# A change to a kernel

A Trainium2 kernel in Tile for eight cores. Each change is traced through the code before it is run; then its result is given, and at the end why.

## The inputs

From the reference program:

~~~python
D_MODEL = 1024
BATCH = 1
SEQ = 1024
DEPTH = 1
HEAD_DIM = 64
ATTN_HEADS = 8
ATTN_KV_HEADS = 2
ATTN_GROUP = ATTN_HEADS // ATTN_KV_HEADS
RET_HEADS = 8
ATTN_WIDTH = ATTN_HEADS * HEAD_DIM
KV_WIDTH = ATTN_KV_HEADS * HEAD_DIM
RET_WIDTH = RET_HEADS * HEAD_DIM
MIX_WIDTH = ATTN_WIDTH + RET_WIDTH
IN_PROJ = ATTN_WIDTH + 2 * KV_WIDTH + 4 * RET_WIDTH
WINDOW = 128
BLOCK = 128
RET_CHUNK = 128
ROPE_THETA = 10000.0
D_FF = -(-8 * D_MODEL // (3 * 256)) * 256
EPS = 1e-6
NEG_INF = -1e30
kernel_name = "hymba_swa_retention_encoder_block"
_drawn_inputs = setup_float32
def setup_float32(seed: int = 0) -> dict:
    key = jax.random.key(0)
    ks = jax.random.split(key, 16)
    f32 = jnp.float32
    nrm = lambda k, shape, fan_in: jax.random.normal(k, shape, f32) * fan_in ** -0.5
    base_decay = np.log(1.0 - 2.0 ** (-5.0 - np.arange(RET_HEADS))).astype(np.float32)
    base_decay = jnp.asarray(base_decay)[None, :]
    return {
        "x": jax.random.normal(ks[0], (BATCH, SEQ, D_MODEL), f32),
        "attn_norm_w": 1.0 + 0.02 * jax.random.normal(ks[1], (DEPTH, D_MODEL), f32),
        "w_in": nrm(ks[2], (DEPTH, D_MODEL, IN_PROJ), D_MODEL),
        "q_norm_w": 1.0 + 0.02 * jax.random.normal(ks[3], (DEPTH, HEAD_DIM), f32),
        "k_norm_w": 1.0 + 0.02 * jax.random.normal(ks[4], (DEPTH, HEAD_DIM), f32),
        "attn_sink": 0.5 * jax.random.normal(ks[5], (DEPTH, ATTN_HEADS), f32),
        "ret_log_decay_fwd": base_decay * (1.0 + 0.05 * jax.random.normal(ks[6], (DEPTH, RET_HEADS), f32)),
        "ret_log_decay_bwd": base_decay * (1.0 + 0.05 * jax.random.normal(ks[7], (DEPTH, RET_HEADS), f32)),
        "ret_norm_w": 1.0 + 0.02 * jax.random.normal(ks[8], (DEPTH, RET_WIDTH), f32),
        "w_out": nrm(ks[9], (DEPTH, MIX_WIDTH, D_MODEL), MIX_WIDTH),
        "ffn_norm_w": 1.0 + 0.02 * jax.random.normal(ks[10], (DEPTH, D_MODEL), f32),
        "w_gate": nrm(ks[11], (DEPTH, D_MODEL, D_FF), D_MODEL),
        "w_up": nrm(ks[12], (DEPTH, D_MODEL, D_FF), D_MODEL),
        "w_down": nrm(ks[13], (DEPTH, D_FF, D_MODEL), D_FF),
    }
def setup_float32(seed=0):
    import zlib
    import numpy as np
    out = dict(_drawn_inputs(seed))
    spreads = {}
    factors = {'attn_norm_w': 2.84,
     'q_norm_w': 8.0,
     'k_norm_w': 8.0,
     'attn_sink': 8.0,
     'ret_norm_w': 6.842,
     'ffn_norm_w': 4.222}
    for name, (base, spread) in spreads.items():
        noise = np.random.default_rng([zlib.crc32(name.encode()), seed]).standard_normal(out[name].shape)
        drawn = base * np.exp(spread * noise) if base else spread * noise
        out[name] = __import__('jax').numpy.asarray(drawn.astype(out[name].dtype))
    for name, factor in factors.items():
        out[name] = (out[name] * factor).astype(out[name].dtype)
    return out
def setup_inputs():
    return {k: jnp.asarray(v).astype(jnp.bfloat16) for k, v in setup_float32(0).items()}
~~~

## The kernel

This version passes the check below. Parts that the changes do not touch are left out, as marked.

~~~python
from contextlib import ExitStack
import numpy as np
import ml_dtypes
from concourse import bass, mybir
from concourse.libnrt import PhysicalAddress, get_dma_mask_from_physical, logical_to_physical_core_id
BF = mybir.dt.bfloat16
F32 = mybir.dt.float32
ALL = [list(range(8))]
ACTF = mybir.ActivationFunctionType
OP = mybir.AluOpType
AX = mybir.AxisListType
EPS = 1e-6
# ... lines 13 to 20 left out
C_E1D, C_E2D, C_EX = 0, 128, 256
C_T = 384
C_ROPE = 420
C_MASK = C_ROPE + 512
C_N = C_MASK + 768
def _tables():
# ... lines 27 to 30 left out
    for c in range(8):
# ... lines 32 to 63 left out
        halo = [2 * q - 1, 2 * q + 2]
# ... lines 65 to 80 left out
def _peers(arm):
    base = arm.logical - arm.logical % 8
    return arm.logical % 8, [logical_to_physical_core_id(base + r, arm.node_id_4, trn_type="TRN2") for r in range(8)]
def _mask(ph, src, dst):
    return 0xFFFF if src == dst else get_dma_mask_from_physical(ph[src], ph[dst])
def _send(cc, ph, rank, to, src, dst, sem):
    pa = PhysicalAddress.from_phys(ph[to])
    cc.remote_dma_fused([bass.RemoteDMATransfer(
        dma_engine_mask=_mask(ph, rank, to), srcs=[src],
        dsts=[bass.Dst(dst, rid=pa.rid, pnc=pa.pnc, write_sem=sem.sem)])])
def swap_with_sibling(tc, cc, r, dst, src):
    for arm in tc.SwitchCoreId([mybir.EngineType.Pool], n=256):
# ... lines 93 to 107 stand in the diff
    btab = nc.inline_tensor(bt_np, name="btab")
    ftab = nc.inline_tensor(ft_np.reshape(8, 128, 256), name="ftab")
    itab = nc.inline_tensor(np.eye(128).astype(ml_dtypes.bfloat16), name="itab")
    x, out = ins["x"], outs[0]
    def after(a, b):
        tc.add_manual_dep(a.ins, b.ins.name, mybir.DependencyInfo(
            mybir.DependencyClass.Sync, mybir.DependencyReason.DATA), reason="load pacing")
    with tc.sbuf_pool(name="sb", bufs=1) as sb, tc.sbuf_pool(name="wk", bufs=2) as wk, \
            tc.psum_pool(name="ps", bufs=1) as ps, ExitStack() as stack:
        def mm(nm="mm"):
            return ps.tile([128, 512], F32, name="mm", tag="mm", bufs=6)
        def tp():
            return ps.tile([128, 1024], BF, name="tp", tag="tp", bufs=2)
        nrow = sb.tile([16, 128], BF, name="nrow")
        idn_t = sb.tile([128, 128], BF, name="idn")
# ... lines 123 to 127 left out
        ff = sb.tile([128, 2, 2, 64], F32, name="ff")
        dec = sb.tile([128, 3, 4], BF, name="dec")
        tb = sb.tile([128, C_N], BF, name="tb")
        wkv = sb.tile([128, 8, 512], BF, name="wkv", tag="wkv")
        qkw = sb.tile([128, 2, 64], BF, name="qkw")
        wq = sb.tile([128, 8, 512], BF, name="wq", tag="wq")
        wrg = sb.tile([128, 8, 256], BF, name="wrg", tag="wrg")
        rnw = sb.tile([128, 4, 64], BF, name="rnw")
        idn = idn_t[:]
        def ld(out, in_):
            nc.sync.dma_start(out=out, in_=in_)
        ld(xx[:, 0, :], x[0, 0:128, :])
        ld(idn_t[:], itab[:, :])
        ld(xx[:, 1, :], x[0, 128:256, :])
        ld(nrow[0:8, :], ins["attn_norm_w"][0].rearrange("(k p) -> k p", p=128))
        pid = nc.partition_id()
        par = pid % 2
        oth = 1 - par
        nc.scalar.dma_start(out=wak[:, :, 0:64], in_=w_in[:, :, bass.ds(512 + par * 64, 64)])
# ... lines 147 to 162 stand in the diff
        ld(wrg[:], w_in[:, :, bass.ds(2304 + par * 256, 256)])
        ld(tb[:, C_MASK:C_N], tsrc[:, C_MASK:C_N])
        ld(dec[:, 2, :], ins["attn_sink"][0:1, bass.ds(par * 4, 4)].to_broadcast([128, 4]))
        ld(rnw[:].rearrange("p a b -> p (a b)"), ins["ret_norm_w"][0:1, bass.ds(par * 256, 256)].to_broadcast([128, 256]))
        ld(nrow[8:16, :], ins["ffn_norm_w"][0].rearrange("(k p) -> k p", p=128))
        xsel = [xx[:, 0, :], xx[:, 1, :]]
        w_out = ins["w_out"][0]
        wo = [sb.tile([128, 4, 1024], BF, name=f"wo{i}", tag=f"wo{i}") for i in range(2)]
# ... lines 171 to 178 left out
        def load_wo(dep):
            for i, pr in enumerate((par, oth)):
                for hf in range(2):
                    pace(nc.sync.dma_start(out=wo[i][:, 2 * hf:2 * hf + 2, :],
                                           in_=w_out[bass.ds(512 * hf + pr * 256, 256), :].rearrange("(c p) f -> p c f", p=128)), dep)
        GU = [(0, 3), (3, 6), (6, 9), (9, 11)]
        def load_gu(i, dep):
            a, b = GU[i]
            for k in (0, 4):
                for w, nm in ((wg, "w_gate"), (wu, "w_up")):
                    pace(nc.sync.dma_start(out=w[:, k:k + 4, a * 128:b * 128],
                                           in_=ins[nm][0].rearrange("(k p) c -> p k c", p=128)[:, k:k + 4, a * 128:b * 128]), dep)
        def load_wd(dep):
            wd = [None] * 11
            j = 0
            for tag, n in (("wkv", 4), ("wak", 1), ("wq", 4), ("wrg", 2)):
                w = sb.tile([128, n, 1024], BF, name="wd" + tag, tag=tag)
                for a in range(0, n, 2):
                    b = min(n, a + 2)
                    pace(nc.sync.dma_start(out=w[:, a:b, :], in_=ins["w_down"][0, (j + a) * 128:(j + b) * 128, :].rearrange("(k p) c -> p k c", p=128)), dep)
                for i in range(n):
                    wd[j + i] = w[:, i, :]
                j += n
            return wd
        mhalf = sb.tile([128, 16], F32, name="mhalf")
# ... lines 204 to 217 stand in the diff
        wr = sb.tile([128, 2, 2, 2, 64], F32, name="wr")
        def rope_table(eng, i):
            for t in range(2):
                eng.tensor_tensor(out=wr[:, t, i, 0, :], in0=ff[:, t, 0, :], in1=qkw[:, i, :], op=OP.mult)
                eng.tensor_tensor(out=wr[:, t, i, 1, :].rearrange("p (a b) -> p a b", a=2),
                                  in0=ff[:, t, 1, :].rearrange("p (a b) -> p a b", a=2),
                                  in1=qkw[:, i, :].rearrange("p (a b) -> p a b", a=2)[:, ::-1, :], op=OP.mult)
# ... lines 225 to 233 left out
        xT = []
        ss = sb.tile([128, 2], F32, name="ss")
        ms = sb.tile([128, 2], F32, name="ms")
        def bank():
            return ps.tile([128, 1024], BF, name="mmb", tag="mm", bufs=6)
        def x_square(t):
            sq = wk.tile([128, 1024], BF, name="sq", bufs=1)
            nc.scalar.activation(sq[:], xsel[t], ACTF.Square, accum_out=ss[:, t:t + 1])
        x_square(0)
        for t in range(2):
            pa, pb = tp(), bank()
            for k in range(8):
                dst = pa[:, k * 128:(k + 1) * 128] if k < 5 else pb[:, (k - 5) * 128:(k - 4) * 128]
                nc.tensor.transpose(dst, xsel[t][:, k * 128:(k + 1) * 128], idn)
            xo = sb.tile([128, 8, 128], BF, name=f"xT{t}")
            nc.vector.tensor_tensor(out=xo[:, 0:5, :], in0=pa[:, 0:640].rearrange("p (k n) -> p k n", k=5),
                                    in1=nw[:, 0:5].unsqueeze(2).to_broadcast([128, 5, 128]), op=OP.mult)
            for k in (5, 6, 7):
                nc.scalar.activation(xo[:, k, :], pb[:, (k - 5) * 128:(k - 4) * 128], ACTF.Copy, scale=nw[:, k:k + 1])
# ... lines 253 to 271 stand in the diff
        def ea_ops(h):
            nc.scalar.activation(ea[:, h, :], tb[:, C_E1D:C_E1D + 128], ACTF.Copy, scale=L[:, 0, h:h + 1])
            nc.vector.scalar_tensor_tensor(out=ea[:, h, :], in0=tb[:, C_E2D:C_E2D + 128], scalar=L[:, 1, h:h + 1], in1=ea[:, h, :], op0=OP.mult, op1=OP.add)
        def proj(t, w, n):
            p_ = mm()
            for k in range(8):
                nc.tensor.matmul(p_[:, 0:n], lhsT=xT[t][:, k, :], rhs=w[:, k, 0:n], start=k == 0, stop=k == 7)
            return p_
        v4 = lambda a: a.rearrange("p h (a b) -> p h a b", a=2)
        def rope(src, cos, sin, H, dt, nm):
            t1 = wk.tile([128, H, 64], dt, name=nm + "a")
            t2 = wk.tile([128, H, 64], dt, name=nm + "b")
            nc.vector.tensor_tensor(out=t1[:], in0=src, in1=cos.unsqueeze(1).to_broadcast([128, H, 64]), op=OP.mult)
            nc.vector.tensor_tensor(out=v4(t2[:]), in0=v4(src)[:, :, ::-1, :],
                                    in1=sin.rearrange("p (a b) -> p a b", a=2).unsqueeze(1).to_broadcast([128, H, 2, 32]), op=OP.mult)
            return t1, t2
        rope_table(nc.vector, 1)
        pak = [proj(t, wak, 128) for t in range(2)]
# ... lines 290 to 295 left out
        r2 = sb.tile([128, 2], F32, name="r2")
        rsqrt(r2[:], ms[:], 2)
        ep2 = sb.tile([128, 2], F32, name="ep2")
        nc.vector.tensor_scalar_mul(ep2[:], ms[:], EPS)
        rx = [r2[:, t:t + 1] for t in range(2)]
        epsx = [ep2[:, t:t + 1] for t in range(2)]
        kss = sb.tile([128, 2], F32, name="kss")
        kms = sb.tile([128, 2], F32, name="kms")
        ks = []
        for t in range(2):
# ... lines 306 to 331 stand in the diff
            c = C_ROPE + t * 256 + 128
            t1, t2 = rope(krv[:, 0], tb[:, c:c + 64], tb[:, c + 64:c + 128], 4, BF, "rk")
            k2 = sb.tile([128, 4, 64], BF, name=f"rk{t}")
            nc.vector.tensor_tensor(out=k2[:], in0=t1[:], in1=t2[:], op=OP.add)
# ... lines 336 to 409 stand in the diff
            th = wk.tile([128, 256], BF, name="rgt")
            nc.scalar.activation(th[:], prg[t][:, 0:256], ACTF.Tanh, scale=hr2[:, t:t + 1])
            nc.scalar.activation(z[:], prg[t][:, 0:256], ACTF.Copy, scale=hr2[:, t:t + 1])
            pend.append((z, th))
        def gate_pool(t):
            z, th = pend[t]
            zw = wk.tile([128, 256], BF, name="rgw")
            nc.gpsimd.tensor_tensor(out=zw[:], in0=z[:], in1=rnw[:].rearrange("p a b -> p (a b)"), op=OP.mult)
            s_ = sb.tile([128, 4, 64], BF, name=f"sg{t}")
            s2_ = s_[:].rearrange("p a b -> p (a b)")
# ... lines 420 to 445 stand in the diff
            qxi[t] = qx
        rows = lambda h: slice((h % 2) * 64, (h % 2) * 64 + 64)
        def ret_scores(t):
            s2 = [mm(), mm()]
            for h in range(4):
                nc.tensor.matmul(s2[h % 2][:, (h // 2) * 128:(h // 2) * 128 + 128], lhsT=rkT[t][rows(h), h // 2, :], rhs=rqT[t][rows(h), h, :], start=True, stop=True)
            sd = sb.tile([128, 4, 128], BF, name=f"sd{t}")
            for a in range(2):
# ... lines 454 to 482 stand in the diff
            msk, mraw = st
            cm = C_MASK + t * 384
            for h in hs:
                mk = wk.tile([128, 384], F32, name="mk", tag="mk", bufs=6)
                nc.vector.tensor_tensor_reduce(out=mk[:], in0=s4[h][:, 0:384], in1=tb[:, cm:cm + 384], scale=sc[t][:, h:h + 1], scalar=NEG,
                                               op0=OP.add, op1=OP.max, accum_out=mraw[:, h:h + 1])
                msk.append(mk)
            return st
        def attn_shift(t, mraw):
            nm_ = sb.tile([128, 4], F32, name=f"nm{t}")
            nc.vector.scalar_tensor_tensor(out=nm_[:], in0=mraw[:], scalar=-1.0, in1=nsink[:], op0=OP.mult, op1=OP.min)
# ... lines 494 to 527 stand in the diff
            den = sb.tile([128, 4], F32, name=f"den{t}")
            nc.vector.tensor_tensor(out=den[:], in0=ov[:, :, 64], in1=es[:], op=OP.add)
            rd = sb.tile([128, 4], F32, name=f"rd{t}")
            nc.vector.reciprocal(rd[:], den[:])
            nc.vector.tensor_tensor(out=y[:, 0:4, :], in0=ov[:, :, 0:64], in1=rd[:].unsqueeze(2).to_broadcast([128, 4, 64]), op=OP.mult)
# ... lines 533 to 538 left out
        def ret_sq(t, o_):
            sq = wk.tile([128, 4, 64], F32, name="osq", tag="f256", bufs=4)
            nc.scalar.activation(sq[:], h4(o_[:, 0:256]), ACTF.Square)
            return sq
        def ret_norm2(items):
# ... lines 544 to 549 left out
            def rest():
              res = {}
              for t, o_, sq in items:
                og = wk.tile([128, 4, 64], F32, name="og", tag="f256", bufs=4)
                nc.vector.tensor_tensor(out=og[:], in0=h4(o_[:, 0:256]), in1=sg[t][:], op=OP.mult)
                res[t] = (og, rr[:, t])
              return res
            return rest
        def ret_out(t, st, y):
            og, rr = st
            nc.vector.tensor_tensor(out=y[:, 4:8, :], in0=og[:], in1=rr.unsqueeze(2).to_broadcast([128, 4, 64]), op=OP.mult)
        ys = [sb.tile([128, 8, 64], BF, name=f"y{t}") for t in range(2)]
        yTs = [sb.tile([128, 4, 128], BF, name=f"yT{t}") for t in range(2)]
        def y_tr(t, part, eng):
            pt = tp()
# ... lines 565 to 567 left out
            dst = yTs[t][:, 2 * part:2 * part + 2, :]
# ... lines 569 to 577 left out
        def ret_norm(t, o_, sq):
            oss = sb.tile([128, 4], F32, name=f"oss{t}")
            rr = sb.tile([128, 4], F32, name=f"rr{t}")
            nc.vector.tensor_reduce(out=oss[:], in_=sq[:], axis=AX.X, op=OP.add)
            nc.vector.tensor_scalar(out=oss[:], in0=oss[:], scalar1=1.0 / 64, scalar2=EPS, op0=OP.mult, op1=OP.add)
            rsqrt(rr[:], oss[:], 4)
            return rr
        def ret_gate(t, o_):
# ... lines 586 to 601 stand in the diff
                sq = wk.tile([128, 1024], BF, name="sq", bufs=1)
                nc.scalar.activation(sq[:, a:b], hb[:, t, a:b], ACTF.Square, accum_out=hs[:, t, i:i + 1])
            nc.vector.tensor_reduce(out=hm[:, t:t + 1], in_=hs[:, t], axis=AX.X, op=OP.add)
            nc.vector.tensor_scalar(out=hm[:, t:t + 1], in0=hm[:, t:t + 1], scalar1=1.0 / 1024, scalar2=EPS, op0=OP.mult, op1=OP.add)
            rsqrt(hr[:, t:t + 1], hm[:, t:t + 1], 1)
# ... lines 607 to 621 left out
        def ffn_mm(t, js):
            p_ = mm()
            for i, j in enumerate(js):
                for g, w in enumerate((wg, wu)):
                    for k in range(8):
                        last = nc.tensor.matmul(p_[:, (2 * g + i) * 128:(2 * g + i) * 128 + 128], lhsT=w[:, k, j * 128:(j + 1) * 128],
                                                rhs=mT[:, t, k, :], start=k == 0, stop=k == 7)
            return p_, js, last
        def ffn_act(t, st):
            p_, js, _ = st
            n = len(js) * 128
            th = wk.tile([128, 256], F32, name="th")
            nc.scalar.activation(th[:, 0:n], p_[:, 0:n], ACTF.Tanh, scale=0.5)
            ga = wk.tile([128, 256], F32, name="ga")
            nc.vector.scalar_tensor_tensor(out=ga[:, 0:n], in0=th[:, 0:n], scalar=1.0, in1=p_[:, 0:n], op0=OP.add, op1=OP.mult)
            nc.vector.scalar_tensor_tensor(out=actT[:, js[0]:js[0] + len(js), t, :], in0=ga[:, 0:n].rearrange("p (j n) -> p j n", n=128), scalar=0.5,
# ... lines 638 to 723 stand in the diff
        def down(i, t):
            a, b = PIECES[i]
            p_ = mm()
            for j in range(11):
                nc.tensor.matmul(p_[:, 0:b - a], lhsT=actT[:, j, bass.ds(t, 1), :].rearrange("p o n -> p (o n)"), rhs=wd[j][:, a:b], start=j == 0, stop=j == 10)
            return p_
        def sib_part(i):
# ... lines 731 to 733 left out
            swap_with_sibling(tc, cc, cc.sems[i], drs[i][:], dss[i][:])
        def own_part(i):
# ... lines 736 to 742 left out
            gather_to_first(tc, cc, cc.sems[4 + i], gats[i], fin[:])
# ... lines 744 to 753 left out
~~~

## The check

Each version is built for the chip and then run in the instruction-level simulator with its race detector on. The run must end, and the outputs must be finite and agree with the reference within bounds. A version can fail by a data race, a semaphore race, a deadlock, NaN or inf, wrong values, a read of memory that it has not written, or a refusal by the build. The simulator fills memory that was never written with NaN and refuses most reads of bytes that still belong to an earlier tile. Tile gives a tile its slot at its first write; tiles of one tag take their slots in the order in which the code first writes them, while other ready work may be reordered; a deadlock over slots is found when the kernel is built.

## Change 1, to the kernel above

~~~diff
--- before.py
+++ after.py
@@ -93,15 +93,20 @@
         rank, ph = _peers(arm)
         _send(cc, ph, rank, rank ^ 1, src, dst, r)
     cc.wait_inc(r, 16, acquire=[dst])
+def _count(ph, dst, srcs):
+    return sum(bin(_mask(ph, k, dst)).count("1") for k in srcs)
+def exchange(tc, cc, r, dst, moves):
+    for arm in tc.SwitchCoreId([mybir.EngineType.Pool], n=256):
+        rank, ph = _peers(arm)
+        for d, o, i in moves:
+            _send(cc, ph, rank, (rank + d) % 8, i, o, r)
+        cc.wait_inc(r, _count(ph, rank, [(rank - d) % 8 for d, _, _ in moves]), acquire=dst)
 def gather_to_first(tc, cc, r, dst, src):
     for arm in tc.SwitchCoreId([mybir.EngineType.Pool], n=256):
         rank, ph = _peers(arm)
         _send(cc, ph, rank, 0, src, dst[:, rank, :], r)
         if rank == 0:
-            cc.wait_inc(r, sum(bin(_mask(ph, k, 0)).count("1") for k in range(8)), acquire=[dst])
-def all_gather(cc, r, dst, src):
-    cc.remote_dma_broadcast_einops(dst, src, remote_sem=r, repeat="R p f -> S p R f")
-    cc.wait_inc(r, 16, acquire=[dst])
+            cc.wait_inc(r, _count(ph, 0, range(8)), acquire=[dst])
 def kernel(tc, ins, outs):
     nc = tc.nc
     bt_np, ft_np = _tables()
@@ -147,16 +152,15 @@
         nc.scalar.dma_start(out=wak[:, :, 64:128], in_=w_in[:, :, bass.ds(640 + par * 64, 64)])
         nc.scalar.preload_act_table_set("exp_and_others")
         tsrc = btab[bass.ds(pid, 1)].rearrange("o p c -> p (o c)")
-        for i, k in enumerate((0, 4)):
+        for k in (0, 4):
             ld(wkv[:, k:k + 4, 0:256], w_in[:, k:k + 4, bass.ds(1280 + par * 256, 256)])
             ld(wkv[:, k:k + 4, 256:512], w_in[:, k:k + 4, bass.ds(1792 + par * 256, 256)])
-            if i == 0:
-                ld(ff[:].rearrange("p a b c -> p (a b c)"), ftab[bass.ds(pid, 1)].rearrange("o p c -> p (o c)"))
-                ld(qkw[:, 0, :], ins["q_norm_w"][0:1, :].to_broadcast([128, 64]))
-                ld(qkw[:, 1, :], ins["k_norm_w"][0:1, :].to_broadcast([128, 64]))
-                ld(dec[:, 0, :], ins["ret_log_decay_fwd"][0:1, bass.ds(par * 4, 4)].to_broadcast([128, 4]))
-                ld(dec[:, 1, :], ins["ret_log_decay_bwd"][0:1, bass.ds(par * 4, 4)].to_broadcast([128, 4]))
-                ld(tb[:, 0:C_MASK], tsrc[:, 0:C_MASK])
+        ld(ff[:].rearrange("p a b c -> p (a b c)"), ftab[bass.ds(pid, 1)].rearrange("o p c -> p (o c)"))
+        ld(qkw[:, 1, :], ins["k_norm_w"][0:1, :].to_broadcast([128, 64]))
+        ld(dec[:, 0, :], ins["ret_log_decay_fwd"][0:1, bass.ds(par * 4, 4)].to_broadcast([128, 4]))
+        ld(dec[:, 1, :], ins["ret_log_decay_bwd"][0:1, bass.ds(par * 4, 4)].to_broadcast([128, 4]))
+        ld(tb[:, 0:C_MASK], tsrc[:, 0:C_MASK])
+        ld(qkw[:, 0, :], ins["q_norm_w"][0:1, :].to_broadcast([128, 64]))
         for k in (0, 4):
             ld(wq[:, k:k + 4, 0:256], w_in[:, k:k + 4, bass.ds(par * 256, 256)])
             ld(wq[:, k:k + 4, 256:512], w_in[:, k:k + 4, bass.ds(768 + par * 256, 256)])
@@ -204,14 +208,14 @@
         nc.vector.memset(mhalf[:], -0.5)
         def rsqrt(dst, src, n):
             nc.gpsimd.tensor_tensor(out=dst, in0=src, in1=mhalf[:, 0:n], op=OP.pow)
-        ex = sb.tile([128, 388], BF, name="ex")
+        ex = sb.tile([128, 2, 194], BF, name="ex")
         exf = sb.tile([128, 256], BF, name="exf")
-        agk = sb.tile([128, 8, 388], BF, name="agk", tag="agk")
-        agf = sb.tile([128, 8, 256], BF, name="agf")
-        nc.gpsimd.memset(ex[:, 256:388], 1.0)
+        halo = [sb.tile([128, 194], BF, name=f"halo{t}") for t in range(2)]
+        rinp = sb.tile([128, 3, 256], BF, name="rinp")
+        nc.gpsimd.memset(ex[:, :, 192:194], 1.0)
         yTr = [sb.tile([128, 4, 128], BF, name=f"yTr{t}") for t in range(2)]
         mT = sb.tile([128, 2, 8, 128], BF, name="mT")
-        cc = stack.enter_context(tc.collective(replica_groups=ALL, sems=4, shared_outs=[agk[:], agf[:], yTr[0][:], yTr[1][:]]))
+        cc = stack.enter_context(tc.collective(replica_groups=ALL, sems=4, shared_outs=[halo[0][:], halo[1][:], rinp[:], yTr[0][:], yTr[1][:]]))
         stack.enter_context(tc.manual_schedule(engines={mybir.EngineType.PE, mybir.EngineType.DVE, mybir.EngineType.Activation, mybir.EngineType.Pool}))
         bc = lambda i: g9[:, i, :].unsqueeze(2).to_broadcast([128, 4, 64])
         h4 = lambda a: a.rearrange("p (h d) -> p h d", h=4)
@@ -253,19 +257,12 @@
             xT.append(xo)
         x_square(1)
         L = sb.tile([128, 2, 4], F32, name="L")
-        nc.vector.scalar_tensor_tensor(out=L[:], in0=dec[:, 0:2, :], scalar=-1.0, in1=dec[:, 0:2, :], op0=OP.mult, op1=OP.min)
         nsink = sb.tile([128, 4], F32, name="nsink")
         e9 = sb.tile([128, 9, 4], F32, name="e9")
         e9b = sb.tile([128, 9, 4], F32, name="e9b")
-        T = lambda i: tb[:, C_T + 9 * i:C_T + 9 * i + 9].unsqueeze(2).to_broadcast([128, 9, 4])
         g9 = sb.tile([128, 9, 4], F32, name="g9")
         lr = sb.tile([128, 2, 4], F32, name="lr")
-        nc.vector.tensor_tensor(out=e9[:], in0=T(0), in1=L[:, 0, :].unsqueeze(1).to_broadcast([128, 9, 4]), op=OP.mult)
-        nc.vector.tensor_tensor(out=e9b[:], in0=T(1), in1=L[:, 1, :].unsqueeze(1).to_broadcast([128, 9, 4]), op=OP.mult)
-        nc.vector.tensor_tensor(out=lr[:], in0=L[:], in1=tb[:, C_T + 27:C_T + 29].unsqueeze(2).to_broadcast([128, 2, 4]), op=OP.mult)
-        nc.vector.tensor_tensor(out=e9[:], in0=e9[:], in1=e9b[:], op=OP.add)
-        nc.vector.tensor_tensor(out=lr[:, 0, :], in0=lr[:, 0, :], in1=lr[:, 1, :], op=OP.add)
-        nc.vector.tensor_tensor(out=e9[:], in0=e9[:], in1=T(2), op=OP.add)
+        T = lambda i: tb[:, C_T + 9 * i:C_T + 9 * i + 9].unsqueeze(2).to_broadcast([128, 9, 4])
         DT = sb.tile([128, 4, 128], F32, name="DT")
         XI = sb.tile([128, 4, 128], BF, name="XI")
         ea = sb.tile([128, 4, 128], F32, name="ea")
@@ -306,26 +303,34 @@
             sq = wk.tile([128, 64], F32, name="ksq")
             nc.scalar.activation(sq[:], pak[t][:, 0:64], ACTF.Square, accum_out=kss[:, t:t + 1])
         for t in range(2):
-            nc.scalar.activation(ex[:, 256 + 66 * t:320 + 66 * t], pak[t][:, 64:128], ACTF.Copy, scale=rx[t])
+            t1, t2 = rope(pak[t][:, 0:64].unsqueeze(1), wr[:, t, 1, 0, :], wr[:, t, 1, 1, :], 1, F32, "ak")
+            k_ = wk.tile([128, 64], F32, name="ks")
+            nc.vector.tensor_tensor(out=k_[:], in0=t1[:, 0, :], in1=t2[:, 0, :], op=OP.add)
+            ks.append(k_)
         for t in range(2):
             nc.vector.tensor_scalar(out=kms[:, t:t + 1], in0=kss[:, t:t + 1], scalar1=1.0 / 64, scalar2=epsx[t], op0=OP.mult, op1=OP.add)
         fk = sb.tile([128, 2], F32, name="fk")
         rsqrt(fk[:], kms[:], 2)
         for t in range(2):
-            t1, t2 = rope(pak[t][:, 0:64].unsqueeze(1), wr[:, t, 1, 0, :], wr[:, t, 1, 1, :], 1, F32, "ak")
-            k_ = wk.tile([128, 64], F32, name="ks")
-            nc.vector.tensor_tensor(out=k_[:], in0=t1[:, 0, :], in1=t2[:, 0, :], op=OP.add)
-            ks.append(k_)
-        nc.scalar.activation(g9[:], e9[:], ACTF.Exp)
-        for h in range(4):
-            ea_ops(h)
+            nc.scalar.activation(ex[:, t, 128:192], pak[t][:, 64:128], ACTF.Copy, scale=rx[t])
+        nc.vector.scalar_tensor_tensor(out=L[:], in0=dec[:, 0:2, :], scalar=-1.0, in1=dec[:, 0:2, :], op0=OP.mult, op1=OP.min)
+        nc.vector.tensor_tensor(out=e9[:], in0=T(0), in1=L[:, 0, :].unsqueeze(1).to_broadcast([128, 9, 4]), op=OP.mult)
+        nc.vector.tensor_tensor(out=e9b[:], in0=T(1), in1=L[:, 1, :].unsqueeze(1).to_broadcast([128, 9, 4]), op=OP.mult)
+        nc.vector.tensor_tensor(out=lr[:], in0=L[:], in1=tb[:, C_T + 27:C_T + 29].unsqueeze(2).to_broadcast([128, 2, 4]), op=OP.mult)
+        nc.vector.tensor_tensor(out=e9[:], in0=e9[:], in1=e9b[:], op=OP.add)
+        nc.vector.tensor_tensor(out=lr[:, 0, :], in0=lr[:, 0, :], in1=lr[:, 1, :], op=OP.add)
+        nc.vector.tensor_tensor(out=e9[:], in0=e9[:], in1=T(2), op=OP.add)
         kds = []
         for t in range(2):
             kd = wk.tile([128, 2, 64], BF, name="kd")
             nc.vector.tensor_scalar(out=kd[:], in0=ks[t][:].unsqueeze(1).to_broadcast([128, 2, 64]), scalar1=fk[:, t:t + 1], scalar2=None, op0=OP.mult)
             kds.append(kd)
+        nc.scalar.activation(g9[:], e9[:], ACTF.Exp)
+        rope_table(nc.gpsimd, 0)
         rk, rv, kzs = [], [], []
-        pq = []
+        kps = tp()
+        for t in range(2):
+            nc.tensor.transpose(kps[:, t * 128:(t + 1) * 128], kds[t][:].rearrange("p a d -> p (a d)"), idn)
         def ret_keys(t):
             krv = sb.tile([128, 2, 4, 64], BF, name=f"krv{t}")
             nc.scalar.activation(krv[:], pkv[t][:].rearrange("p (a h d) -> p a h d", a=2, h=4), ACTF.Copy, scale=rx[t])
@@ -336,74 +341,91 @@
             kz = sb.tile([128, 4, 2, 64], BF, name=f"kz{t}")
             for a, eng in ((1, nc.gpsimd), (0, nc.vector)):
                 eng.tensor_tensor(out=kz[:, :, a, :], in0=k2[:], in1=g9[:, a, :].unsqueeze(2).to_broadcast([128, 4, 64]), op=OP.mult)
-            for h in (2 * t, 2 * t + 1):
-                nc.scalar.activation(XI[:, h, :], tb[:, C_EX:C_EX + 128], ACTF.Exp, scale=lr[:, 0, h:h + 1])
             rk.append(k2); rv.append(krv[:, 1]); kzs.append(kz)
+        def xi_ops(h):
+            nc.scalar.activation(XI[:, h, :], tb[:, C_EX:C_EX + 128], ACTF.Exp, scale=lr[:, 0, h:h + 1])
+        nc.vector.tensor_copy(ex[:, :, 0:128], kps[:, 0:256].rearrange("p (t n) -> p t n", t=2))
+        exchange(tc, cc, cc.sems[0], [halo[0][:], halo[1][:]], [(2, halo[0][:], ex[:, 1, :]), (6, halo[1][:], ex[:, 0, :])])
         ret_keys(0)
-        pq.append(proj(0, wq, 512))
-        kps = tp()
+        ret_keys(1)
+        ep64 = sb.tile([128, 2], F32, name="ep64")
+        nc.vector.tensor_scalar_mul(ep64[:], ep2[:], 64.0)
+        hr2 = sb.tile([128, 2], F32, name="hr2")
+        nc.vector.tensor_scalar_mul(hr2[:], r2[:], 0.5)
+        for h in range(4):
+            ea_ops(h)
+        pq = [proj(0, wq, 512), mm()]
+        aqT, rqT, rkT, qxi, sc, sg = [], [], [], [None, None], [None, None], []
+        qss = sb.tile([128, 2, 4], F32, name="qss")
+        qms = sb.tile([128, 2, 4], F32, name="qms")
+        prg, qas, qds = [], [], []
+        def pq1(ks_):
+            for k in ks_:
+                nc.tensor.matmul(pq[1][:], lhsT=xT[1][:, k, :], rhs=wq[:, k, :], start=k == 0, stop=k == 7)
+        def q_square(t, src):
+            for h in range(4):
+                sq = wk.tile([128, 64], F32, name="qsq")
+                nc.scalar.activation(sq[:], src[:, h], ACTF.Square, accum_out=qss[:, t, h:h + 1])
+        def q_scale(t):
+            nc.vector.tensor_scalar(out=qms[:, t], in0=qss[:, t], scalar1=1.0, scalar2=ep64[:, t:t + 1], op0=OP.mult, op1=OP.add)
+            fq = sb.tile([128, 4], F32, name=f"fq{t}")
+            rsqrt(fq[:], qms[:, t], 4)
+            sc[t] = fq
+        def q_rope(t, src):
+            t1, t2 = rope(src, wr[:, t, 0, 0, :], wr[:, t, 0, 1, :], 4, F32, "aq")
+            qa = wk.tile([128, 4, 64], BF, name="qa")
+            nc.vector.tensor_tensor(out=qa[:], in0=t1[:], in1=t2[:], op=OP.add)
+            qas.append(qa)
+        def rq_rope(t, qr):
+            c = C_ROPE + t * 256
+            t1, t2 = rope(qr, tb[:, c:c + 64], tb[:, c + 64:c + 128], 4, BF, "rq")
+            qd = wk.tile([128, 4, 2, 64], BF, name="qd")
+            nc.vector.tensor_tensor(out=qd[:], in0=t1[:].unsqueeze(2).to_broadcast([128, 4, 2, 64]),
+                                    in1=t2[:].unsqueeze(2).to_broadcast([128, 4, 2, 64]), op=OP.add)
+            qds.append(qd)
+        big = [sb.tile([128, 8, 128], BF, name=f"qkT{t}") for t in range(2)]
+        def aq_transposes(t):
+            pt = tp()
+            for j in range(2):
+                nc.tensor.transpose(pt[:, j * 128:(j + 1) * 128], qas[t][:, 2 * j:2 * j + 2, :].rearrange("p a d -> p (a d)"), idn)
+            nc.scalar.activation(big[t][:, 0:2, :], pt[:, 0:256].rearrange("p (k n) -> p k n", k=2), ACTF.Copy)
+            aqT.append(big[t][:, 0:2, :])
+        def r_transposes(t):
+            pt = tp()
+            for j in range(2):
+                nc.tensor.transpose(pt[:, j * 128:128 + j * 128], rk[t][:, 2 * j:2 * j + 2, :].rearrange("p a d -> p (a d)"), idn)
+            for h in range(4):
+                nc.tensor.transpose(pt[:, 256 + h * 128:384 + h * 128], qds[t][:, h, :, :].rearrange("p a d -> p (a d)"), idn)
+            nc.scalar.activation(big[t][:, 2:8, :], pt[:, 0:768].rearrange("p (k n) -> p k n", k=6), ACTF.Copy)
+            rkT.append(big[t][:, 2:4, :]); rqT.append(big[t][:, 4:8, :])
+        kvp = ps.tile([128, 2, 4, 64], F32, name="kvp", tag="mm", bufs=6)
+        pq1(range(4))
         for t in range(2):
-            nc.tensor.transpose(kps[:, t * 128:(t + 1) * 128], kds[t][:].rearrange("p a d -> p (a d)"), idn)
-        nc.vector.tensor_copy(ex[:, 0:256], kps[:, 0:256])
-        rope_table(nc.gpsimd, 0)
-        all_gather(cc, cc.sems[0], agk[:], ex[:])
-        ret_keys(1)
-        pq.append(proj(1, wq, 512))
-        kvp = ps.tile([128, 2, 4, 64], F32, name="kvp", tag="mm", bufs=6)
-        def kv_state(t):
             for h in range(4):
                 nc.tensor.matmul(kvp[:, t, h, :], lhsT=kzs[t][:, h, :, :].rearrange("p a d -> p (a d)"), rhs=rv[t][:, h, :], start=True, stop=True)
-        kv_state(0)
-        kv_state(1)
+        av0 = h4(pq[0][:, 0:256])
+        q_rope(0, av0)
+        q_square(0, av0)
+        qr0 = wk.tile([128, 4, 64], BF, name="qr")
+        nc.scalar.activation(qr0[:], h4(pq[0][:, 256:512]), ACTF.Copy, scale=rx[0])
+        q_scale(0)
         f1 = sb.tile([128, 4, 64], F32, name="f1")
         f2 = sb.tile([128, 4, 64], F32, name="f2")
         kv = sb.tile([128, 2, 4, 64], F32, name="kv")
         nc.vector.tensor_tensor(out=f1[:], in0=kvp[:, 0], in1=bc(3), op=OP.mult)
         nc.vector.tensor_tensor(out=f2[:], in0=kvp[:, 1], in1=bc(4), op=OP.mult)
-        nc.vector.tensor_tensor(out=h4(exf[:]), in0=f1[:], in1=f2[:], op=OP.add)
-        all_gather(cc, cc.sems[3], agf[:], exf[:])
-        prg = []
-        halo = [None, None]
-        slots = [(pid + 6) % 8, (pid + 2) % 8]
-        for t in range(2):
-            o = 1 - t
-            hk = sb.tile([128, 194], BF, name=f"halo{t}")
-            hc = nc.gpsimd.tensor_copy(hk[:, 0:128], agk[:, bass.ds(slots[t], 1), o * 128:(o + 1) * 128].rearrange("p o c -> p (o c)"))
-            nc.gpsimd.tensor_copy(hk[:, 128:194], agk[:, bass.ds(slots[t], 1), 256 + o * 66:322 + o * 66].rearrange("p o c -> p (o c)"))
-            halo[t] = hk
-        load_wo(hc)
-        load_gu(0, hc)
-        ep64 = sb.tile([128, 2], F32, name="ep64")
-        nc.vector.tensor_scalar_mul(ep64[:], ep2[:], 64.0)
-        hr2 = sb.tile([128, 2], F32, name="hr2")
-        nc.vector.tensor_scalar_mul(hr2[:], r2[:], 0.5)
-        aqT, rqT, rkT, qxi, sc, sg = [], [], [], [None, None], [], []
-        qss = sb.tile([128, 2, 4], F32, name="qss")
-        qms = sb.tile([128, 2, 4], F32, name="qms")
-        st = []
-        for t in range(2):
-            av = h4(pq[t][:, 0:256])
-            qr = wk.tile([128, 4, 64], BF, name="qr")
-            for h in range(4):
-                sq = wk.tile([128, 64], F32, name="qsq")
-                nc.scalar.activation(sq[:], av[:, h], ACTF.Square, accum_out=qss[:, t, h:h + 1])
-            nc.scalar.activation(qr[:], h4(pq[t][:, 256:512]), ACTF.Copy, scale=rx[t])
-            if t == 0:
-                nc.scalar.activation(DT[:], ea[:], ACTF.Exp)
-                nc.scalar.activation(kv[:], kvp[:], ACTF.Copy)
-            t1, t2 = rope(av, wr[:, t, 0, 0, :], wr[:, t, 0, 1, :], 4, F32, "aq")
-            qa = wk.tile([128, 4, 64], BF, name="qa")
-            nc.vector.tensor_tensor(out=qa[:], in0=t1[:], in1=t2[:], op=OP.add)
-            nc.vector.tensor_scalar(out=qms[:, t], in0=qss[:, t], scalar1=1.0, scalar2=ep64[:, t:t + 1], op0=OP.mult, op1=OP.add)
-            fq = sb.tile([128, 4], F32, name=f"fq{t}")
-            rsqrt(fq[:], qms[:, t], 4)
-            sc.append(fq)
-            c = C_ROPE + t * 256
-            t1, t2 = rope(qr[:], tb[:, c:c + 64], tb[:, c + 64:c + 128], 4, BF, "rq")
-            qd = wk.tile([128, 4, 2, 64], BF, name="qd")
-            nc.vector.tensor_tensor(out=qd[:], in0=t1[:].unsqueeze(2).to_broadcast([128, 4, 2, 64]),
-                                    in1=t2[:].unsqueeze(2).to_broadcast([128, 4, 2, 64]), op=OP.add)
-            st.append((qa, qd))
+        exfo = nc.vector.tensor_tensor(out=h4(exf[:]), in0=f1[:], in1=f2[:], op=OP.add)
+        exchange(tc, cc, cc.sems[3], [rinp[:]], [(2 * k, rinp[:, 3 - k, :], exf[:]) for k in (1, 2, 3)])
+        load_wo(exfo)
+        aq_transposes(0)
+        pq1(range(4, 8))
+        aq1 = sb.tile([128, 512], F32, name="aq1")
+        rq_rope(0, qr0[:])
+        xi_ops(0)
+        xi_ops(1)
+        nc.scalar.activation(aq1[:], pq[1][:], ACTF.Copy)
+        nc.scalar.activation(kv[:], kvp[:], ACTF.Copy)
+        nc.vector.tensor_scalar_mul(nsink[:], dec[:, 2, :], -1.0)
         pend = []
         def gate(t):
             z = wk.tile([128, 256], BF, name="rgz")
@@ -420,26 +442,6 @@
             nc.gpsimd.tensor_tensor(out=s2_, in0=th[:], in1=zw[:], op=OP.mult)
             nc.gpsimd.tensor_tensor(out=s2_, in0=s2_, in1=zw[:], op=OP.add)
             sg.append(s_)
-        def q_transposes(t):
-            qa, qd = st[t]
-            pt = tp()
-            for j in range(2):
-                nc.tensor.transpose(pt[:, j * 128:(j + 1) * 128], qa[:, 2 * j:2 * j + 2, :].rearrange("p a d -> p (a d)"), idn)
-            big = sb.tile([128, 8, 128], BF, name=f"qkT{t}", tag=f"qkT{t}")
-            nc.scalar.activation(big[:, 0:2, :], pt[:, 0:256].rearrange("p (k n) -> p k n", k=2), ACTF.Copy)
-            for j in range(2):
-                nc.tensor.transpose(pt[:, 256 + j * 128:384 + j * 128], rk[t][:, 2 * j:2 * j + 2, :].rearrange("p a d -> p (a d)"), idn)
-            for h in range(4):
-                nc.tensor.transpose(pt[:, 512 + h * 128:640 + h * 128], qd[:, h, :, :].rearrange("p a d -> p (a d)"), idn)
-            nc.scalar.activation(big[:, 2:8, :], pt[:, 256:1024].rearrange("p (k n) -> p k n", k=6), ACTF.Copy)
-            aqT.append(big[:, 0:2, :]); rkT.append(big[:, 2:4, :]); rqT.append(big[:, 4:8, :])
-        prg.append(proj(0, wrg, 256))
-        q_transposes(0)
-        prg.append(proj(1, wrg, 256))
-        gate(0)
-        gate(1)
-        q_transposes(1)
-        nc.vector.tensor_scalar_mul(nsink[:], dec[:, 2, :], -1.0)
         def mk_qxi(t):
             qx = sb.tile([128, 4, 128], BF, name=f"qxi{t}")
             nc.vector.tensor_tensor(out=qx[:], in0=rqT[t], in1=XI[:], op=OP.mult)
@@ -454,29 +456,26 @@
                 nc.vector.tensor_tensor(out=sd[:].rearrange("p (j a) n -> p a j n", a=2)[:, a], in0=h4(s2[a][:])[:, 0:2],
                                         in1=DT[:].rearrange("p (j a) n -> p a j n", a=2)[:, a], op=OP.mult)
             return sd
-        def qk_local(t):
+        def qk(t):
             s4 = [mm() for h in range(4)]
             for h in range(4):
-                nc.tensor.matmul(s4[h][:, 0:256], lhsT=aqT[t][rows(h), h // 2, :], rhs=ex[rows(h), 0:256], start=True, stop=True)
-            return s4
-        def qk_halo(t, s4):
+                nc.tensor.matmul(s4[h][:, 0:256].rearrange("p (t n) -> p t n", t=2), lhsT=aqT[t][rows(h), h // 2, :], rhs=ex[rows(h), :, 0:128], start=True, stop=True)
             for h in range(4):
                 nc.tensor.matmul(s4[h][:, 256:384], lhsT=aqT[t][rows(h), h // 2, :], rhs=halo[t][rows(h), 0:128], start=True, stop=True)
+            return s4
         rin = sb.tile([128, 4, 64], F32, name="rin")
-        for k in range(1, 4):
-            src = agf[:, bass.ds((pid + 2 * k) % 8, 1), :].rearrange("p o (h d) -> p (o h) d", h=4)
-            if k == 1:
-                nc.gpsimd.tensor_tensor(out=rin[:], in0=src, in1=bc(5), op=OP.mult)
-            else:
-                tmp = wk.tile([128, 4, 64], F32, name="rtmp", tag="f256", bufs=4)
-                nc.gpsimd.tensor_tensor(out=tmp[:], in0=src, in1=bc(4 + k), op=OP.mult)
-                nc.gpsimd.tensor_tensor(out=rin[:], in0=rin[:], in1=tmp[:], op=OP.add)
         grin = sb.tile([128, 4, 64], F32, name="grin")
-        gin = nc.gpsimd.tensor_tensor(out=grin[:], in0=rin[:], in1=bc(2), op=OP.mult)
         St = [sb.tile([128, 4, 64], BF, name=f"St{t}") for t in range(2)]
         A, B = slice(0, 64), slice(64, 128)
-        gate_pool(0)
-        gate_pool(1)
+        def states_in():
+            for k in range(3):
+                for h in range(4):
+                    src = rinp[:, k, h * 64:h * 64 + 64]
+                    if k == 0:
+                        nc.vector.tensor_scalar(out=rin[:, h, :], in0=src, scalar1=g9[:, 5, h:h + 1], scalar2=None, op0=OP.mult)
+                    else:
+                        nc.vector.scalar_tensor_tensor(out=rin[:, h, :], in0=src, scalar=g9[:, 5 + k, h:h + 1], in1=rin[:, h, :], op0=OP.mult, op1=OP.add)
+            nc.gpsimd.tensor_tensor(out=grin[:], in0=rin[:], in1=bc(2), op=OP.mult)
         def attn_max(t, s4, hs, st=None):
             if st is None:
                 st = ([], sb.tile([128, 4], F32, name=f"mraw{t}"))
@@ -494,34 +493,35 @@
             es = sb.tile([128, 4], F32, name=f"es{t}")
             nc.vector.tensor_tensor(out=es[:], in0=nm_[:], in1=nsink[:], op=OP.subtract)
             return nm_, es
-        def attn_exp(t, st, dve):
+        def attn_exp(t, st, between=None):
             msk, nm_, es = st
-            vs = [ex[:, 256:321], ex[:, 322:387], halo[t][:, 128:193]]
+            vs = [ex[:, 0, 128:193], ex[:, 1, 128:193], halo[t][:, 128:193]]
             Pm = []
             for h in range(4):
                 P = wk.tile([128, 384], BF, name="P", tag="P", bufs=4)
                 nc.scalar.activation(P[:], msk[h][:], ACTF.Exp, bias=nm_[:, h:h + 1])
                 Pm.append(P)
+                if h == 1 and between:
+                    between()
             nc.scalar.activation(es[:], es[:], ACTF.Exp)
-            def rest():
-                op_ = mm()
-                Ps, PTs = [], []
-                def e(h):
-                    pt = tp()
-                    for j in range(3):
-                        nc.tensor.transpose(pt[:, j * 128:(j + 1) * 128], Pm[h][:, j * 128:(j + 1) * 128], idn)
-                    PT = wk.tile([128, 384], BF, name="PT", tag="PT", bufs=4)
-                    if dve[h]:
-                        nc.vector.tensor_copy(PT[:], pt[:, 0:384])
-                    else:
-                        nc.scalar.activation(PT[:], pt[:, 0:384], ACTF.Copy)
-                    PTs.append(PT)
-                def v(h):
-                    for j in range(3):
-                        nc.tensor.matmul(op_[:, h * 65:h * 65 + 65], lhsT=PTs[h][:, j * 128:(j + 1) * 128], rhs=vs[j], start=j == 0, stop=j == 2)
-                e(0); e(1); v(0); e(2); v(1); e(3); v(2); v(3)
-                rest.res = (op_, es)
-            return rest
+            PTs = []
+            box = []
+            def e(h, dve):
+                pt = tp()
+                for j in range(3):
+                    nc.tensor.transpose(pt[:, j * 128:(j + 1) * 128], Pm[h][:, j * 128:(j + 1) * 128], idn)
+                PT = wk.tile([128, 384], BF, name="PT", tag="PT", bufs=4)
+                if dve:
+                    nc.vector.tensor_copy(PT[:], pt[:, 0:384])
+                else:
+                    nc.scalar.activation(PT[:], pt[:, 0:384], ACTF.Copy)
+                PTs.append(PT)
+            def v(h):
+                if not box:
+                    box.append(mm())
+                for j in range(3):
+                    nc.tensor.matmul(box[0][:, h * 65:h * 65 + 65], lhsT=PTs[h][:, j * 128:(j + 1) * 128], rhs=vs[j], start=j == 0, stop=j == 2)
+            return e, v, lambda: (box[0], es)
         def attn_out(t, st, y):
             op_, es = st
             ov = op_[:, 0:260].rearrange("p (h d) -> p h d", h=4)
@@ -586,16 +586,19 @@
             og = wk.tile([128, 4, 64], F32, name="og", tag="f256", bufs=4)
             nc.vector.tensor_tensor(out=og[:], in0=h4(o_[:, 0:256]), in1=sg[t][:], op=OP.mult)
             return og
-        def state_in(t):
-            R, O = (A, B) if t == 0 else (B, A)
+        def state_copy(t):
+            R = A if t == 0 else B
             nc.scalar.activation(St[t][R], rin[R], ACTF.Copy)
+        def state_add(t):
+            O = B if t == 0 else A
             nc.vector.tensor_tensor(out=St[t][O], in0=grin[O], in1=kv[O, 1 - t], op=OP.add)
         def out_proj(t, hp, recv):
             for f in range(2):
                 for c in range(4):
                     src, wi = (yTr[t], 1) if recv else (yTs[t], 0)
-                    nc.tensor.matmul(hp[f][:], lhsT=src[:, c, :], rhs=wo[wi][:, c, f * 512:(f + 1) * 512],
-                                     start=not recv and c == 0, stop=recv and c == 3)
+                    m = nc.tensor.matmul(hp[f][:], lhsT=src[:, c, :], rhs=wo[wi][:, c, f * 512:(f + 1) * 512],
+                                         start=not recv and c == 0, stop=recv and c == 3)
+            return m
         def h_sum(t, hp):
             for i, (a, b) in enumerate(((0, 256), (256, 512), (512, 768), (768, 1024))):
                 nc.vector.tensor_tensor(out=hb[:, t, a:b], in0=hp[a // 512][:, a % 512:a % 512 + b - a], in1=xsel[t][:, a:b], op=OP.add)
@@ -638,86 +641,111 @@
                                            in1=p_[:, 256:256 + n].rearrange("p (j n) -> p j n", n=128), op0=OP.mult, op1=OP.mult)
         JS = [(0, 1), (2, 3), (4, 5), (6, 7), (8, 9), (10,)]
         sds = [None, None]
-        s4a = qk_local(0)
-        qk_halo(0, s4a)
-        a0 = attn_max(0, s4a, range(4))
+        s4 = qk(0)
+        a0 = attn_max(0, s4, range(4))
         sh0 = attn_shift(0, a0[1])
+        prg.append(proj(0, wrg, 256))
+        r_transposes(0)
+        prg.append(proj(1, wrg, 256))
+        nc.scalar.activation(DT[:], ea[:], ACTF.Exp)
+        gate(0)
+        gate_pool(0)
+        states_in()
         sds[0] = ret_scores(0)
         mk_qxi(0)
-        at0 = attn_exp(0, (a0[0],) + sh0, (0, 1, 0, 1))
-        state_in(0)
-        s4b = qk_local(1)
-        qk_halo(1, s4b)
+        state_add(0)
+        e, v, res = attn_exp(0, (a0[0],) + sh0, lambda: state_copy(0))
+        gate(1)
+        e(0, 1)
+        e(1, 1)
         o0 = ret_mm(0)
         sq0 = ret_sq(0, o0)
-        a1 = attn_max(1, s4b, range(2))
+        v(0)
+        q_rope(1, h4(aq1[:, 0:256]))
+        e(2, 1)
+        v(1)
+        e(3, 1)
+        v(2)
         rr0 = ret_norm(0, o0, sq0)
-        at0()
+        v(3)
+        aq_transposes(1)
+        q_square(1, h4(aq1[:, 0:256]))
         og0 = ret_gate(0, o0)
-        attn_out(0, at0.res, ys[0])
+        attn_out(0, res(), ys[0])
         y_tr(0, 0, 1)
         ret_out(0, (og0, rr0), ys[0])
+        s4 = qk(1)
         y_tr(0, 1, 0)
         swap_with_sibling(tc, cc, cc.sems[1], yTr[0][:], yTs[0][:])
+        q_scale(1)
         hp0 = [mm(), mm()]
-        out_proj(0, hp0, False)
-        attn_max(1, s4b, range(2, 4), a1)
+        first = out_proj(0, hp0, False)
+        for i in range(4):
+            load_gu(i, first)
+        wd = load_wd(first)
+        qr1 = wk.tile([128, 4, 64], BF, name="qr")
+        nc.scalar.activation(qr1[:], h4(aq1[:, 256:512]), ACTF.Copy, scale=rx[1])
+        a1 = attn_max(1, s4, range(4))
         sh1 = attn_shift(1, a1[1])
-        at1 = attn_exp(1, (a1[0],) + sh1, (0, 1, 0, 1))
+        rq_rope(1, qr1[:])
+        xi_ops(2)
+        xi_ops(3)
+        r_transposes(1)
+        e, v, res = attn_exp(1, (a1[0],) + sh1)
+        out_proj(0, hp0, True)
         sds[1] = ret_scores(1)
         mk_qxi(1)
-        out_proj(0, hp0, True)
-        state_in(1)
+        state_copy(1)
+        state_add(1)
+        gate_pool(1)
         dg0 = h_sum(0, hp0)
         o1 = ret_mm(1)
         sq1 = ret_sq(1, o1)
+        e(0, 1)
+        e(1, 0)
+        v(0)
+        e(2, 1)
+        v(1)
+        e(3, 0)
+        v(2)
+        v(3)
         rr1 = ret_norm(1, o1, sq1)
         nrp = tp()
         nc.tensor.transpose(nrp[:, 0:16], nrow[:], idn[0:16, 0:16])
         nc.vector.tensor_copy(nw[:, 8:16], nrp[:, 8:16])
+        og1 = ret_gate(1, o1)
+        attn_out(1, res(), ys[1])
+        ret_out(1, (og1, rr1), ys[1])
         h_transpose(0, dg0)
-        at1()
-        fa = ffn_mm(0, JS[0])
-        load_gu(1, fa[2])
-        load_gu(2, fa[2])
-        load_gu(3, fa[2])
-        wd = load_wd(fa[2])
-        og1 = ret_gate(1, o1)
-        attn_out(1, at1.res, ys[1])
-        ret_out(1, (og1, rr1), ys[1])
-        ffn_act(0, fa)
         y_tr(1, 0, 1)
         y_tr(1, 1, 0)
         swap_with_sibling(tc, cc, cc.sems[2], yTr[1][:], yTs[1][:])
-        fa = ffn_mm(0, JS[1])
-        ffn_act(0, fa)
+        ffn_act(0, ffn_mm(0, JS[0]))
         hp1 = [mm(), mm()]
         out_proj(1, hp1, False)
+        ffn_act(0, ffn_mm(0, JS[1]))
+        out_proj(1, hp1, True)
         fa = ffn_mm(0, JS[2])
-        ffn_act(0, fa)
-        out_proj(1, hp1, True)
-        fa = ffn_mm(0, JS[3])
         dg1 = h_sum(1, hp1)
         ffn_act(0, fa)
-        fa = ffn_mm(0, JS[4])
-        ffn_act(0, fa)
+        ffn_act(0, ffn_mm(0, JS[3]))
         h_transpose(1, dg1)
-        fa = ffn_mm(0, JS[5])
-        ffn_act(0, fa)
-        for js in JS:
-            fa = ffn_mm(1, js)
-            ffn_act(1, fa)
-        stack.pop_all().close()
         PIECES = [(0, 256), (256, 512), (512, 768), (768, 1024)]
-        gats, drs, dss = [], [], []
-        for i, (a, b) in enumerate(PIECES):
+        gats = []
+        for i in range(4):
             if i % 2 == 0:
                 gp = sb.tile([128, 2, 8, 256], BF, name=f"gat{i}", tag=f"wo{i // 2}")
             gats.append(gp[:, i % 2])
+            nc.gpsimd.memset(gats[i], 0.0)
+        ffn_act(0, ffn_mm(0, JS[4]))
+        ffn_act(0, ffn_mm(0, JS[5]))
+        for js in JS:
+            ffn_act(1, ffn_mm(1, js))
+        stack.pop_all().close()
+        drs, dss = [], []
+        for i, (a, b) in enumerate(PIECES):
             drs.append(sb.tile([128, b - a], BF, name=f"drecv{i}"))
             dss.append(sb.tile([128, b - a], BF, name=f"dsib{i}"))
-        for g in gats:
-            nc.gpsimd.memset(g, 0.0)
         cc = stack.enter_context(tc.collective(replica_groups=ALL, sems=8, shared_outs=gats + [g[:] for g in drs]))
         stack.enter_context(tc.manual_schedule(engines={mybir.EngineType.PE, mybir.EngineType.DVE, mybir.EngineType.Activation, mybir.EngineType.Pool}))
         fo = out[0].rearrange("(r p) f -> p r f", p=128)
~~~

### Trace

1. Hunks in order.
- `exchange` and `_count` are added and `all_gather` goes; they touch `cc.sems[0]` and `cc.sems[3]`.
- Small loads are reordered on the sync queue: `ff`, `qkw`, `dec`, `tb`.
- `ex` becomes [128, 2, 194]; `halo[t]` and `rinp` replace `agk` and `agf` in `shared_outs`.
- The vector work for `L`, `e9`, `lr` moves later.
- Key work is reordered, and `XI` leaves `ret_keys` for a new `xi_ops(h)`.
- The q path is split: `pq1`, `aq1`, `q_rope`, `aq_transposes`, `r_transposes`, with `kvp` in tag `mm`.
- `q_transposes` goes, `qk` merges the local and halo scores, and `states_in` reads `rinp`.
- `attn_exp` returns `e`, `v` and a result function.
- `state_in` is split, and `out_proj` returns its last matmul.
- The main sequence is reordered, and the `gats` memsets move before the collective closes.

2. Does each halo come from the right neighbour? The move `(2, halo[0][:], ex[:, 1, :])` sends row tile 1 to rank+2. Rank 0 therefore receives `halo[0]` from rank 6, and rank 5 receives it from rank 3. The old slot was `(pid + 6) % 8` with `o = 1`, the same source. The move with 6 brings tile 0 from rank+2 into `halo[1]`, as the old `(pid + 2) % 8` did. This closes.

3. `rinp`: k = 1 goes to slot 2, sent from rank-2, which is rank+6. The old loop gave pid+6 the factor `bc(7)`, and `states_in` gives slot 2 `g9[:, 7, ...]`. Slot 1 takes rank+4 with factor 6, and slot 0 takes rank+2 with factor 5. All three slots are filled, so every byte read has a sender.

4. Can the semaphore wait pass early? Each arm sends its moves, then waits for the sum of the mask bits of all senders to it. For `cc.sems[0]` that covers rank-2 and rank-6; for `cc.sems[3]` it covers three senders. The total is reached only when every send to this core has posted. No later exchange in this collective reuses either semaphore, since its swaps take 1 and 2. Sends precede the wait on every core, so no ring of waits forms.

5. Who writes `ex` before it is sent? The ones come from `memset(ex[:, :, 192:194], 1.0)`. Columns 128:192 come from the Activation copies of `pak[t][:, 64:128]`. Columns 0:128 come from the vector copy of `kps`. All are emitted before the exchange. Value slices 128:193 give 64 values and a one, which fits the 65 columns of `box[0]`.

6. PSUM slots, tag `mm`, six banks. `pq[0]` and `pq[1]` take two, and `kvp` is first written after `pq1(range(4))`, so first writes run `pq[0]`, `pq[1]`, `kvp`. `pq[1]` and `kvp` lie in different banks, so the starts of `kvp` leave the open group of `pq[1]` intact; the Trainium skill's PSUM page says a starting matmul clears bits only in its own bank. `qk(0)` takes four and the two `prg` make six. `attn_max(0)` frees four before `ret_scores(0)` needs two. Later `qk(1)` with `hp0` is again six, with `o0` and the value tile already read by `ret_gate` and `attn_out`. For t = 1, `hp0`, two score banks, `o1` and the value bank are six. No cycle shows.

7. Tag `tp`, two banks: `e(0)` and `e(1)` are drained by vector copies emitted before `e(2)`. `mk` has six slots: the seventh and eighth tiles wait on exponentials for t = 0 that Activation has already been given. `P` and `PT` have four each, freed in order, and `f256` receives four tiles in all here.

8. `gats` memsets: the tags `wo0` and `wo1` are last read by `out_proj(1, hp1, True)`, emitted earlier. Pool's second swap also precedes. The tile is 2·8·256·2 = 8192 bytes, the same as 4·1024·2 for `wo`. The memset waits for the readers and closes.

9. `wd` loads reuse `wkv`, `wak`, `wq` and `wrg`. The last reads, `prg[1]` and `pq1(range(4, 8))`, precede `first`. Nothing circles back.

10. Moved reads: who writes `XI` before its first read? The tile is `XI = sb.tile([128, 4, 128], ...)`, four heads. The old `ret_keys(t)` wrote heads `(2 * t, 2 * t + 1)`, so both calls filled all four before the q work. The new writer is `xi_ops(h)`, one head per call. The calls are `xi_ops(0)` and `xi_ops(1)` after `rq_rope(0, qr0[:])`, then `xi_ops(2)` and `xi_ops(3)` after `rq_rope(1, qr1[:])`.

11. The reader is `mk_qxi(t)`: `nc.vector.tensor_tensor(out=qx[:], in0=rqT[t], in1=XI[:], op=OP.mult)`. It takes all 4·128 columns whatever t is. `rqT[0]` is `big[0][:, 4:8, :]`, also four heads. In the main sequence `mk_qxi(0)` stands straight after `sds[0] = ret_scores(0)`, before `attn_exp(0, ...)`. The calls for heads 2 and 3 come after `attn_max(1, ...)`, much later in the program.

12. Could tracking still put the late writes first? At the time `mk_qxi(0)` is traced, columns 256:512 of `XI` have no writer, so there is no read-after-write edge for them. The later `xi_ops(2)` instead gets a write-after-read edge on that read, which keeps it behind. Moreover Activation is under the manual schedule, and `xi_ops(2)` stands behind `qr1` and the whole of `attn_exp(0)`. So 256 of the 512 columns are read unwritten on every schedule. No printed line memsets `XI`.

13. What does the read meet? `XI` has its own name in the `bufs=1` pool, so those bytes are memory never written, which the simulator fills with NaN. `qxi[0]` then holds NaN for heads 2 and 3, which is meant to feed the retention output of tile 0; the body of `ret_mm` is left out.

14. Remaining places. `DT` is written by an exponential before `ret_scores(0)`. `nsink` is written before `attn_shift`. `kv` is copied before `state_add(0)`. `lr` is written before any `xi_ops`. `wr[:, t, 0]` is written by Pool's `rope_table` before `q_rope`. All close.

15. Weighing: the slot, semaphore and exchange questions close on the printed lines. The one certain fault is `mk_qxi(0)` reading heads 2 and 3 of `XI` before `xi_ops(2)` and `xi_ops(3)`. It should be met in the simulator as a read of unwritten memory; NaN further on would be the same fault seen later.

Verdict before the run: it reads memory that it has not written, or goes out of bounds (chance of passing: 4 in 100).

### Result

The version read memory that it had not written, or went out of bounds.

~~~text
concourse.bass_interp.WorkerFailure: Worker process crashed during simulation: 2 (exit code 1), 6 (exit code 1), 8 (exit code 1)
Worker 2 raised RuntimeError: Attempt to read data for sbuf tensor XI_228 (id: 47) accessed memory that's partially uninitialized
(The other workers' errors are in this exception's `raised`, and on stderr.)
~~~

## Trying a fix

Steps 10 to 12 found it: `XI_228` (id 47) in the message is `XI`, and its uninitialized part is columns 256:512, heads 2 and 3, at `mk_qxi(0)`. A repair must write both heads earlier; beside `xi_ops(1)` their inputs `tb` and `lr` are already produced.

~~~diff
--- before.py
+++ after.py
@@ -424,4 +424,6 @@
         xi_ops(0)
         xi_ops(1)
+        xi_ops(2)
+        xi_ops(3)
         nc.scalar.activation(aq1[:], pq[1][:], ACTF.Copy)
         nc.scalar.activation(kv[:], kvp[:], ACTF.Copy)
@@ -689,6 +691,4 @@
         sh1 = attn_shift(1, a1[1])
         rq_rope(1, qr1[:])
-        xi_ops(2)
-        xi_ops(3)
         r_transposes(1)
         e, v, res = attn_exp(1, (a1[0],) + sh1)
~~~

All four heads of `XI` are then written before `mk_qxi(0)` is traced, so both calls get a write to wait for. The moved exponentials need only `tb` and `lr`, take no slot, and add no bytes, so no wait can close a ring. What remains is a fault hidden behind this first stop, in the exchanges, the reordered second tile or the early `gats` memsets; the traced order of those looks sound. Chance of passing: 86 in 100.

The patched version passed the check.

The pass confirms that the early writes of heads 2 and 3 remove the stop and that no second fault lay behind it in the check; the patched version was not run on a chip. The patch cures the fault. It gives up the change's late place for these two exponentials, which now stand ahead of the `aq1` and `kv` copies on Activation. By the code, a place just before the exponential into `DT` would also serve.

## Why change 1 failed

The deciding rule is in the code and the message: most reads, this VectorE read of `XI` among them, need an earlier write of every byte they take, and Tile gives no wait for a write that comes later in the program. Before change 1, `ret_keys(0)` and `ret_keys(1)` each wrote two heads, all before `mk_qxi`.

By the code, a chip would be harmed too (not run): `qxi[0]` for heads 2 and 3 would be made from whatever the SBUF bytes held.

The trace in hindsight. Steps 10 to 12 decided it.

Step 4, "then waits for the sum of the mask bits": `cc.wait_inc` here executes nothing; this core's later accesses to the acquired buffers wait for the count, and after the join of the arms they wait for the largest count over the arms.

Step 7, "drained by vector copies emitted before `e(2)`": true for tile 0, but in tile 1 `e(1, 0)` drains through Activation; that copy also precedes `e(2, 1)`.

Step 8, "last read by `out_proj(1, hp1, True)`": true of `wo1` only; `wo0` is last read by `out_proj(1, hp1, False)`, which is also emitted before the memsets.

Step 10, "filled all four before the q work": the old order had `pq.append(proj(0, wq, 512))` between `ret_keys(0)` and `ret_keys(1)`; all four were filled before `mk_qxi`.

Step 13 left `ret_mm`, a left-out body, open; the result did not need it, since the refusal came at the read of `XI`, so the run never came to the NaN in `qxi[0]` that the step foresaw. The patched version passed with the lines of steps 2 to 9 unchanged, which leaves their conclusions standing in the simulator.

To carry over. When a loop that filled a whole tile is split into per-head calls spread through the program, compare the heads written so far with the columns taken by the first reader; `mk_qxi(0)` took all four heads of `XI` although only two had been written.
